# A change to a kernel

A Trainium2 kernel in raw Bass for eight cores. Each change is traced through the code before it is run; then its result is given, and at the end why.

## The inputs

From the reference program:

~~~python
D_MODEL = 1024
BATCH = 2
SEQ = 8192
DEPTH = 1
MIX_WIDTH = D_MODEL
ATTN_WIDTH = MIX_WIDTH // 2
SSM_WIDTH = MIX_WIDTH - ATTN_WIDTH
HEAD_DIM = 64
N_Q_HEADS = ATTN_WIDTH // HEAD_DIM
N_KV_HEADS = 2
KV_GROUP = N_Q_HEADS // N_KV_HEADS
WINDOW = 128
BLOCK = 128
ROPE_THETA = 500000.0
ROT_DIM = HEAD_DIM // 4
SSM_GROUP_CH = 16
N_SSM_GROUPS = SSM_WIDTH // SSM_GROUP_CH
SSM_STATE = 64
DT_MIN = 0.001
DT_MAX = 0.1
D_FF = 128 * ((8 * D_MODEL // 3 + 127) // 128)
CONV_WIDTH = 3
NORM_EPS = 1e-5
Q_COLS = N_Q_HEADS * HEAD_DIM
KV_COLS = N_KV_HEADS * HEAD_DIM
IN_COLS = Q_COLS + 2 * KV_COLS + SSM_WIDTH
MASK_VALUE = -1e30
def setup_inputs(seed: int = 0) -> dict:
    key = jax.random.key(seed)
    ks = jax.random.split(key, 28)
    f32 = jnp.float32
    nrm = lambda k, shape, s: jax.random.normal(k, shape, f32) * s
    gain = lambda k, shape: 1.0 + 0.01 * jax.random.normal(k, shape, f32)
    L_, G, P, C = DEPTH, N_SSM_GROUPS, SSM_STATE, SSM_GROUP_CH
    x = jax.random.normal(ks[0], (BATCH, SEQ, D_MODEL), f32)
    lam_im = math.pi * jnp.broadcast_to(jnp.arange(P, dtype=f32), (L_, G, P)) + 0.01 * jax.random.normal(ks[6], (L_, G, P), f32)
    log_step = jax.random.uniform(ks[7], (L_, G), f32, math.log(DT_MIN), math.log(DT_MAX))
    return {
        "x": x,
        "ln1_g": gain(ks[1], (L_, D_MODEL)),
        "w_in": nrm(ks[2], (L_, D_MODEL, IN_COLS), D_MODEL ** -0.5),
        "b_in": nrm(ks[3], (L_, IN_COLS), 0.02),
        "sinks": nrm(ks[4], (L_, N_Q_HEADS), 1.0),
        "lam_re": -0.5 + 0.01 * jax.random.normal(ks[5], (L_, G, P), f32),
        "lam_im": lam_im,
        "log_step": log_step,
        "ssm_b_re": nrm(ks[8], (L_, G, P, C), (2 * C) ** -0.5),
        "ssm_b_im": nrm(ks[9], (L_, G, P, C), (2 * C) ** -0.5),
        "ssm_c_re": nrm(ks[10], (L_, G, C, P), (2 * P) ** -0.5),
        "ssm_c_im": nrm(ks[11], (L_, G, C, P), (2 * P) ** -0.5),
        "ssm_d": nrm(ks[12], (L_, G, C), 1.0),
        "w_glu": nrm(ks[13], (L_, SSM_WIDTH, SSM_WIDTH), SSM_WIDTH ** -0.5),
        "b_glu": nrm(ks[14], (L_, SSM_WIDTH), 0.02),
        "g_attn": gain(ks[15], (L_, ATTN_WIDTH)),
        "g_ssm": gain(ks[16], (L_, SSM_WIDTH)),
        "w_out": nrm(ks[17], (L_, MIX_WIDTH, D_MODEL), MIX_WIDTH ** -0.5),
        "ln2_g": gain(ks[18], (L_, D_MODEL)),
        "w_up": nrm(ks[19], (L_, D_MODEL, 2 * D_FF), D_MODEL ** -0.5),
        "conv_w": nrm(ks[20], (L_, CONV_WIDTH, 2 * D_FF), CONV_WIDTH ** -0.5),
        "conv_b": nrm(ks[21], (L_, 2 * D_FF), 0.02),
        "w_down": nrm(ks[22], (L_, D_FF, D_MODEL), D_FF ** -0.5),
        "lnf_g": gain(ks[23], (D_MODEL,)),
    }
~~~

## The kernel

This version passes the check below. Parts that the changes do not touch are left out, as marked.

~~~python
import math
from contextlib import ExitStack
import numpy as np
import ml_dtypes
import concourse.bass as bass
import concourse.mybir as mybir
from concourse.bass_utils import run_bass_kernel_spmd
F32 = mybir.dt.float32
I32 = mybir.dt.int32
BF = mybir.dt.bfloat16
AF = mybir.ActivationFunctionType
ALU = mybir.AluOpType
AX = mybir.AxisListType
D = 1024
SEQ = 8192
QT = 2048
NH = 8
G = 32
DFF = 2816
NFC = DFF // 128
# ... lines 21 to 23 left out
NTOK = QT + 128
# ... lines 25 to 30 left out
    def up(self, name, event, by=1):
        self.n[name] = self.n.get(name, 0) + by
        self.value[name, event] = self.n[name]
        return by
    def of(self, name, event):
        return 1 if self.known is None else self.known.value[name, event]
    def last(self, name):
        return 1 if self.known is None else self.known.n[name]
SEMS = """consts memo w_in0 w_in1 w_in2 w_in3 w_in4 w_in5 w_vec w_pool x_in0 x_in1 x_in2 sq std rstd hn hn_tp hnT u_acc u_out z_zero
z_tp z_act z_vec acc rope_in0 rope_in1 rope_a rope_b rope_add v_out v_tiles
score masked mx neg expo esk esk_exp den rden pT pt0 pt1 pv att att_sq att_std att_rstd att_hn att_tp att_mix
ssm_in prep_v prep_a mul_a mul_b comb bx_tp lb kt kt_out t_zero t_put
# ... lines 43 to 50 stand in the diff
PH_P = "ssm_in prep_v prep_a mul_a mul_b comb bx_tp lb kt kt_out t_zero t_put".split()
PH_C = ("ang sin absv cos decay_arg decay coef bu_pre pre swap state st_copy bu rot_v sum_pool scan rot y_acc y_out gelu "
# ... lines 53 to 59 stand in the diff
def build_program(known):
    nc = bass.Bass("TRN2", target_bir_lowering=False)
    cnt = Counts(known)
    def din(name, shape, dt=F32):
        return nc.dram_tensor(name, list(shape), dt, kind="ExternalInput").ap()
    xw = din("xw", [NT, 128, D])
    xo_d = din("xo", [QT, D])
    xh_d = din("xh", [8, D])
    win = din("win", [15, 128, 8 * 128])
    ball_d = din("ball", [128, 11])
    bub_d = din("bub", [128, 512])
    g1_d = din("g1", [128, 8])
    ropec_d = din("ropec", [128, 2304])
    ropes_d = din("ropes", [128, 2304])
    mask_d = din("mask", [128, 512])
    sink_d = din("sinkb", [128, 8])
    flags_d = din("flags", [128, 4])
    identb_d = din("identb", [128, 128], BF)
    swapj_d = din("swapj", [128, 128])
    ones_d = din("onesm", [128, 128])
    lre_d = din("lre", [128, G])
    lim_d = din("lim", [128, G])
    lstep_d = din("lstep", [128, G])
    sgn_d = din("sgn", [128, 1])
    bs1_d = din("bs1", [128, G * 16])
    bs2_d = din("bs2", [128, G * 16])
    cs1_d = din("cs1", [128, G * 16])
    cs2_d = din("cs2", [128, G * 16])
    dsk_d = din("dsk", [128, G])
    jcol_d = din("jcol", [128, NJ])
    wglu_d = din("wglu", [512, 512])
# ... lines 91 to 97 stand in the diff
    wdown_d = din("wdown", [DFF, D])
    lnf_d = din("lnf", [128, D])
    out_d = nc.dram_tensor("out", [QT, D], F32, kind="ExternalOutput").ap()
    hs_d = nc.dram_tensor("hs", [QT, D], F32, kind="Internal").ap()
    gs_d = nc.dram_tensor("gs", [512, 8, NJ], F32, kind="Internal").ap()
    es = ExitStack()
    psum = es.enter_context(nc.psum_tensor("psum", [128, 8, 512], F32))
    ps = [psum[:, i, :] for i in range(8)]
    psb = [p.bitcast(BF) for p in ps]
    psumb = psum[:].rearrange("p a b -> p (a b)").bitcast(BF)
    sem = {s: es.enter_context(nc.semaphore(s)) for s in SEMS}
    def at(name, event):
        return sem[name], cnt.of(name, event)
    def end(name):
        return sem[name], cnt.last(name)
    def up(name, event, by=1):
        return sem[name], cnt.up(name, event, by)
    base = (nc.sbuf_base + 31) // 32 * 32
    top = [0]
    def f32(name, n):
        t = nc.alloc_sbuf_tensor_at(name, [128, n], F32, offset=base + 4 * top[0])
        top[0] += (n + 7) // 8 * 8
        return t[:]
    def bf(name, n):
        t = nc.alloc_sbuf_tensor_at(name, [128, n], BF, offset=base + 4 * top[0])
        top[0] += (n // 2 + 7) // 8 * 8
        return t[:]
    ident_b = bf("ident_b", 128)
# ... lines 126 to 129 left out
    sinkb = f32("sink_s", 8)
    ball = f32("ball_s", 11)
    bub = f32("bub_s", 512)
    g1 = f32("g1_s", 8)
    sgn = f32("sgn_s", 1)
    dsk = f32("dsk_s", G)
# ... lines 136 to 148 stand in the diff
    zf = zflat.bitcast(F32)
    yv = zf.rearrange("p (g t) -> p g t", g=G)
    yq = zf.rearrange("p (c w) -> p c w", c=4)
    ybq = zflat.rearrange("p (c w) -> p c w", c=4)
    YBO = 2 * 8 * NJ
    R_Q = top[0]
    qTt = bf("qT", 4 * 17 * 128).rearrange("p (c t) -> p c t", c=4)
    kTt = bf("kT", 18 * 128)
    Vt = bf("V", 18 * 128).rearrange("p (j n) -> p j n", j=18)
    R_A = top[0]
    winb = bf("winb", 8 * 1920).rearrange("p (c n) -> p c n", c=8)
    hnT = [bf(f"hnT{i}", 8 * 1024).rearrange("p (c t b) -> p c t b", c=8, t=8) for i in range(2)]
    xt = [f32(f"xt{i}", 1024) for i in range(3)]
    hnb = [bf(f"hnb{i}", 1024) for i in range(3)]
    ub = [bf(f"ub{i}", 8 * 512).rearrange("p (g t c) -> p g t c", g=G, t=8) for i in range(2)]
    vT = bf("vT", 1024).rearrange("p (n t b) -> p n t b", t=8, b=16)
# ... lines 165 to 169 left out
    top[0] = R_Q
    wst = [f32(f"wst{i}", 1024) for i in range(6)]
    top[0] = R_A
    mixT = bf("mixT", 8 * QT).rearrange("p (c t) -> p c t", c=8)
    mixH = bf("mixH", 64).rearrange("p (c t) -> p c t", c=8)
    R_B = top[0]
# ... lines 176 to 184 left out
    top[0] = R_Q
# ... lines 186 to 189 left out
    top[0] = R_B
# ... lines 191 to 206 left out
    top[0] = R_XB
    Cd = bf("Cd", 4096).rearrange("p (g n) -> p g n", g=G)
    top[0] = R_P
# ... lines 210 to 213 left out
    assert top[0] <= R_XB
    R_M = R_A + 4 * QT // 2
    top[0] = R_M
    bs1, bs2, cs1, cs2 = (f32(nm, 512).rearrange("p (g c) -> p g c", g=G) for nm in ["bs1_s", "bs2_s", "cs1_s", "cs2_s"])
    Kt = bf("Kt", G * 128).rearrange("p (g n) -> p g n", g=G)
    assert top[0] <= R_B - 32
    SSM_IN = [(pr["lre"], lre_d), (pr["lim"], lim_d), (pr["dt"], lstep_d)] + [
        (t.rearrange("p g c -> p (g c)"), d) for t, d in [(bs1, bs1_d), (bs2, bs2_d), (cs1, cs1_d), (cs2, cs2_d)]]
    top[0] = R_M
    D1 = f32("D1", 8 * 256).rearrange("p (g j) -> p g j", g=8)
    D2 = f32("D2", 8 * 256).rearrange("p (g j) -> p g j", g=8)
    top[0] = R_P
# ... lines 226 to 229 left out
    wv = f32("wv", 2 * NJ).rearrange("p (g j) -> p g j", g=2)
    P1 = [bf(f"P1{i}", 2 * NJ).rearrange("p (g j) -> p g j", g=2) for i in range(2)]
    P2 = [bf(f"P2{i}", 2 * NJ).rearrange("p (g j) -> p g j", g=2) for i in range(2)]
    AB = f32("AB", 16)
    st = f32("st", 8)
    assert top[0] <= 53215, top[0]
# ... lines 236 to 241 stand in the diff
    hn2H = bf("hn2H", 64).rearrange("p (c t) -> p c t", c=8)
    R_H = top[0]
    top[0] = R_B
    gsg = f32("gsg", 8 * 4 * NJ).rearrange("p (t c n) -> p t c n", t=8, c=4)
    grs = f32("grs", 8 * NJ).rearrange("p (t n) -> p t n", t=8)
    gx2 = [f32(f"gx2{i}", 4 * NJ).rearrange("p (c n) -> p c n", c=4) for i in range(2)]
    wstD = f32("wstD", 8 * 256).rearrange("p (c n) -> p c n", c=8)
    xt2 = [f32(f"xr{i}", 1024) for i in range(2)]
    ht2 = [f32(f"ht{i}", 1024) for i in range(2)]
    hb2 = [bf(f"hb{i}", 1024) for i in range(2)]
    st2 = [f32(f"st2{i}", 2) for i in range(2)]
    assert top[0] <= 53215, top[0]
    top[0] = R_Z
# ... lines 255 to 282 stand in the diff
    wout_v = wout_d.rearrange("(c p) n -> p c n", p=128)
    wd_v = wdown_d.rearrange("(f p) n -> p f n", p=128)
    def bc16(t):
        return t.unsqueeze(2).to_broadcast([128, G, 16])
    WCH = [(ch, i % 6) for i, ch in enumerate((6, 7, 8, 9, 4, 14, 0, 10, 1, 11, 2, 12, 3, 13, 5))]
# ... lines 288 to 293 left out
    def jobs_in_slot(i):
        w, t = divmod(i, 8)
# ... lines 296 to 303 left out
    def rope_cols(w, h, cj):
        if cj == 5:
            lo, nn, nt = (4 * h, 8, 4) if w > 5 else (0, 2, 8)
# ... lines 307 to 330 left out
    def pe(e):
# ... lines 332 to 339 left out
        def project_u(t):
            if t == 0:
                for ch in (6, 8):
                    e.wait_ge(*at("w_vec", ch))
                    e.wait_ge(*at("w_pool", ch + 1))
# ... lines 345 to 360 left out
        def project(w, kind, h, n):
            hn = hnT[w % 2]
            if kind == "r":
                cols, num = rope_cols(w, h, n)[0:2]
                for i, (s, ch) in enumerate((("rope_a", n), ("rope_b", 10 + n))):
# ... lines 366 to 370 left out
                    ins.then_inc(*up("acc", b))
            elif kind == "v":
# ... lines 373 to 377 left out
                ins.then_inc(*up("acc", b))
            else:
# ... lines 380 to 384 left out
                ins.then_inc(*up("acc", b))
# ... lines 386 to 398 left out
        def scores(n):
            for h in range(8):
                b0 = 64 * (h // 4)
# ... lines 402 to 473 left out
        for k in range(4):
# ... lines 475 to 484 left out
            e.matmul(ps[0][:, 0:8], swapj, AB[:, 8:16], start=True, stop=True).then_inc(*up("swap", k))
# ... lines 486 to 493 left out
        e.wait_ge(*end("w_glu"))
        def glu(t):
            for m in range(4):
                k = t * 4 + m
                if k >= 6:
                    e.wait_ge(*at("gate", k - 6))
# ... lines 500 to 502 left out
                ins.then_inc(*up("glu", k))
        glu(0)
        for t in range(8):
            if t + 1 < 8:
                glu(t + 1)
            e.wait_ge(*at("gsq", t))
            if t >= 2:
                e.wait_ge(*at("gms", t - 2))
            for kc in range(4):
                ins = e.matmul(ps[6 + t % 2][:, 0:NJ], onesm, gx2[t % 2][:, kc, :], start=(kc == 0), stop=(kc == 3))
            ins.then_inc(*up("gss", t))
        e.wait_ge(*end("w_out"))
        e.wait_ge(*end("mix_s"))
        e.wait_ge(*end("mix_h"))
        def oproj(n):
            for hf in range(2):
                if n > 0:
                    e.wait_ge(*at("res", (n - 1, hf)))
                for f in range(8):
                    if n == 0:
                        ins = e.matmul(ps[4 + hf][0:8, :], mixH[:, f, :], woutb[:, f, hf * 512:(hf + 1) * 512], start=(f == 0), stop=(f == 7))
                    else:
                        ins = e.matmul(ps[4 + hf], mixT[:, f, (n - 1) * 128:n * 128], woutb[:, f, hf * 512:(hf + 1) * 512], start=(f == 0), stop=(f == 7))
                ins.then_inc(*up("proj", (n, hf)))
        oproj(0)
        for n in range(17):
            if n + 1 < 17:
                oproj(n + 1)
            r = 8 if n == 0 else 128
            e.wait_ge(*at("res_hn", n))
            if n >= 2:
                e.wait_ge(*at("hn2T", n - 2))
            for c in range(8):
                ins = e.transpose(psb[6 + n % 2][:, c * r:(c + 1) * r], hb2[n % 2][0:r, c * 128:(c + 1) * 128], ident_b[0:r, 0:r])
# ... lines 537 to 572 stand in the diff
                for f in range(NFC):
                    ins = e.matmul(ps[(n % 2) * 2 + hf], actT[:, f, n * 128:(n + 1) * 128], wdb[:, f, hf * 512:(hf + 1) * 512], start=(f == 0), stop=(f == NFC - 1))
                ins.then_inc(*up("down", (n, hf)))
    def act(e):
        e.wait_ge(*end("consts"))
        e.wait_ge(*end("memo"))
        def square(t):
# ... lines 580 to 583 left out
            e.activation(hnb[s], xt[s], AF.Square, scale=1.0 / 32, accum_out=sst[s][:, 0:1]).then_inc(*up("sq", t))
            e.wait_ge(*at("sq", t))
            e.activation(sst[s][:, 1:2], sst[s][:, 0:1], AF.Sqrt, bias=epst).then_inc(*up("std", t))
        def turned(t):
            w = t // 8
            e.wait_ge(*at("hn_tp", t))
            if t >= 16:
                e.wait_ge(*at("u_acc", t - 16))
                if t % 8 == 0 and w - 2 in last_job:
                    e.wait_ge(*at("acc", last_job[w - 2]))
            e.activation(hnT[w % 2][:, :, t % 8, :], psb[6 + t % 2].rearrange("p (c t) -> p c t", c=8), AF.Copy).then_inc(*up("hnT", t))
        square(0)
        for i in range(NT + 1):
# ... lines 597 to 600 left out
            for w, c in z_slot(i):
                k = 4 * w + c
                if k % 2 == 0:
                    e.wait_ge(*at("z_tp", k))
                    e.activation(Z[:, c * 8:(c + 1) * 8, 1 + 128 * w:129 + 128 * w], psb[2].rearrange("p (g b) -> p g b", g=8),
                                 AF.Copy).then_inc(*up("z_act", k))
        for s in PH_A:
            e.wait_ge(*end(s))
        def expo(n):
# ... lines 610 to 612 left out
            for h in range(8):
                e.activation(pbf[n % 2][:, h, :], ssb[:, h, :], AF.Exp, bias=negm[:, h:h + 1],
                             accum_out=rsum[:, h:h + 1]).then_inc(*up("expo", (n, h)))
# ... lines 616 to 618 left out
        for n in range(17):
# ... lines 620 to 624 left out
            e.activation(ptb[:, 0:8, :], psb[4].rearrange("p (j q) -> p j q", j=8), AF.Copy).then_inc(*up("pt0", n))
            e.wait_ge(*at("att_sq", n))
            e.activation(arstd, ass, AF.Sqrt, bias=epst).then_inc(*up("att_std", n))
            e.wait_ge(*at("att_tp", n))
            src = psb[7][:, 0:512].rearrange("p (c t b) -> p c t b", c=4, b=16)
            if n == 0:
                e.activation(mixH[:, 0:4, :], src[:, :, :, 15], AF.Copy).then_inc(*up("att_mix", n))
# ... lines 632 to 643 left out
        e.activation(pr["R"], pr["a"], AF.Exp, scale=2048.0).then_inc(*up("prep_a", "R"))
        for nm, x, ab, s_, c_ in (("p", an9, ki9, pw[0][1], pw[0][0]), ("w", pr["th2"], pr["ab"], pr["fB"], pr["fA"])):
# ... lines 646 to 648 left out
            e.activation(c_, ab, AF.Sin, bias=halfpi, scale=-1.0).then_inc(*up("prep_a", ("cos", nm)))
        for i, dst in enumerate((LBx, LB[2], LB[1], LB[0])):
            for hf in range(2):
                k = 2 * i + hf
                e.wait_ge(*at("bx_tp", k))
                e.activation(dst[:, hf * 16:(hf + 1) * 16, :], psumb[:, hf * 2048:(hf + 1) * 2048].rearrange("p (g n) -> p g n", g=16),
                             AF.Copy).then_inc(*up("lb", k))
        for g4 in range(8):
            e.wait_ge(*at("kt", g4))
            e.activation(Kt[0:16, g4 * 4:(g4 + 1) * 4, :], ps[4 + g4 % 4][0:16, :].rearrange("p (g n) -> p g n", g=4),
                         AF.Copy).then_inc(*up("kt_out", g4))
        for s in PH_P:
            e.wait_ge(*end(s))
        def tables(k):
# ... lines 663 to 670 left out
            e.activation(C1[i], C1[i], AF.Sin, bias=halfpi, scale=-1.0).then_inc(*up("cos", k))
# ... lines 672 to 681 left out
        def gate(t):
            for m in range(4):
                k = t * 4 + m
                e.wait_ge(*at("glu", k))
                e.activation(gsg[:, t, m, :], ps[k % 6][:, 0:NJ], AF.Sigmoid, bias=bglu[:, m:m + 1]).then_inc(*up("gate", k))
        gate(0)
        for t in range(8):
            if t + 1 < 8:
                gate(t + 1)
            e.wait_ge(*at("gated", t))
            if t >= 2:
                e.wait_ge(*at("gss", t - 2))
            e.activation(gx2[t % 2], gsg[:, t, :, :], AF.Square, scale=512.0 ** -0.5).then_inc(*up("gsq", t))
        e.wait_ge(*at("gms", 7))
# ... lines 696 to 701 stand in the diff
        for n in range(17):
            if n + 1 < 17:
                root2(n + 1)
            e.wait_ge(*at("res_tp", n))
            if n == 0:
                e.activation(hn2H, psb[6][:, 0:64].rearrange("p (c t) -> p c t", c=8), AF.Copy).then_inc(*up("hn2T", n))
            else:
                e.activation(hn2T[:, :, (n - 1) * 128:n * 128], psb[6 + n % 2].rearrange("p (c t) -> p c t", c=8),
# ... lines 710 to 749 stand in the diff
        e.wait_ge(*end("consts"))
        def weight(ch, s):
            e.wait_ge(*at(f"w_in{s}", ch))
            e.tensor_tensor(winb[:, :, ch * 128:(ch + 1) * 128], wst[s].rearrange("p (c n) -> p c n", c=8),
                            g1.unsqueeze(2).to_broadcast([128, 8, 128]), ALU.mult).then_inc(*up("w_vec", ch))
        def norm(t):
# ... lines 756 to 760 left out
        def u_out(t):
# ... lines 762 to 765 left out
            e.scalar_tensor_tensor(ub[w % 2][:, :, t % 8, :], bub.rearrange("p (g c) -> p g c", g=G), flags[:, w // 2:w // 2 + 1],
                                   ps[t % 2].rearrange("p (g c) -> p g c", g=G), ALU.mult, ALU.add).then_inc(*up("u_out", t))
        def rope(w, h, cj):
# ... lines 769 to 780 left out
            for s, ps_b, dst, bias, tab in (("rope_a", b, tA, ball[:, cj:cj + 1], c_), ("rope_b", b + 1, tB, ball[:, 5 + cj:6 + cj], s_)):
                e.wait_ge(*at("acc", ps_b))
# ... lines 783 to 785 left out
                e.scalar_tensor_tensor(o, x, bias, tab, ALU.add, ALU.mult).then_inc(*up(s, (w, h, cj)))
        for ch in (6, 8):
            weight(ch, {6: 0, 8: 2}[ch])
        norm(0)
        for i in range(NT + 1):
# ... lines 791 to 800 left out
            for w, kind, h, n in jobs_in_slot(i):
                if kind == "r":
                    rope(w, h, n)
                elif kind == "v":
                    b = acc_at["v_out", (w, h)]
                    e.wait_ge(*at("acc", b))
# ... lines 807 to 809 left out
                    e.tensor_scalar(dst.rearrange("p n t b -> p t n b"), ps[4 + b % 2][:, 0:num].rearrange("p (t n b) -> p t n b", t=nt, b=16),
                                    ball[:, 10:11], None, ALU.add).then_inc(*up("v_out", (w, h)))
                else:
                    b = acc_at["v_tiles", (w, h)]
                    e.wait_ge(*at("acc", b))
# ... lines 815 to 818 left out
        def softmax(n):
            mk = maskt[:, 0:256] if n == 1 else maskt[:, 256:512]
            for k in range(4):
# ... lines 822 to 824 left out
                e.scalar_tensor_tensor(ssb[:, 2 * k:2 * k + 2, :], ps[k].rearrange("p (h k) -> p h k", h=2), 0.125,
                                       mk.unsqueeze(1).to_broadcast([128, 2, 256]), ALU.mult, ALU.add).then_inc(*up("masked", (n, k)))
# ... lines 827 to 833 left out
            e.tensor_tensor(esk, sinkb, negm, ALU.add).then_inc(*up("esk", n))
            e.wait_ge(*at("esk_exp", n))
            e.tensor_tensor(den, rsum, esk, ALU.add).then_inc(*up("den", n))
# ... lines 837 to 839 left out
        for n in range(17):
# ... lines 841 to 853 left out
            e.scalar_tensor_tensor(attb, att, 1.0 / 512, att, ALU.mult, ALU.mult, accum_out=ass).then_inc(*up("att_sq", n))
# ... lines 855 to 863 left out
        def step(ins, event=None):
# ... lines 865 to 928 left out
        for i in range(14):
# ... lines 930 to 935 left out
            if i < 8:
                if i >= 2:
                    e.wait_ge(*at("bx_tp", i - 2))
                e.tensor_tensor(xb[i % 2], x1, second(i), ALU.add if i in (2, 3) else ALU.subtract).then_inc(*up("comb", i))
# ... lines 940 to 949 left out
        def angles(k):
# ... lines 951 to 960 left out
            e.scalar_tensor_tensor(x, ki.bitcast(I32), -TWO_PI, x, ALU.mult, ALU.add).then_inc(*up("ang", (k, 2)))
            e.wait_ge(*at("ang", (k, 2)))
            e.tensor_scalar(x, x, PI, -PI, ALU.min, ALU.max).then_inc(*up("ang", (k, 3)))
        def earlier(k):
# ... lines 965 to 970 left out
            for gi in range(8):
                e.wait_ge(*at("bu_pre", (k, gi // 2)))
                F = ps[gi // 2][:, gi % 2 * 256:gi % 2 * 256 + 256]
                for i, dd in enumerate((D1, D2)):
# ... lines 975 to 977 left out
                    e.scalar_tensor_tensor(junk, F, 1.0, dd[:, gi, ::-1], ALU.mult, ALU.mult,
                                           accum_out=AB[:, 8 * i + gi:8 * i + gi + 1]).then_inc(*up("pre", (k, gi, i)))
            e.wait_ge(*at("swap", k))
            e.scalar_tensor_tensor(st, ps[0][:, 0:8], sgn[:, 0:1], AB[:, 0:8], ALU.mult, ALU.add).then_inc(*up("state", k))
            e.wait_ge(*at("state", k))
        def rotate(q):
# ... lines 984 to 986 left out
            e.tensor_tensor(tm1[q % 2], ps[q % 2].rearrange("p (g j) -> p g j", g=2), C1[i][:, 2 * j:2 * j + 2, 1:NJ], ALU.mult).then_inc(*up("rot_v", (q, 0)))
# ... lines 988 to 990 left out
            e.tensor_tensor(tm2, ps[2 + q % 2].rearrange("p (g j) -> p g j", g=2), S1[i][:, 2 * j:2 * j + 2, 1:NJ], ALU.mult).then_inc(*up("rot_v", (q, 1)))
        def scan(q):
# ... lines 993 to 998 left out
            for n in range(2):
                g = 2 * q + n
                e.tensor_tensor_scan(wv[:, n, 1:NJ], p["rho8"][:, g:g + 1].to_broadcast([128, 256]), tm1[q % 2][:, n, :], st[:, 2 * j + n:2 * j + n + 1],
                                     ALU.mult, ALU.add).then_inc(*up("scan", (q, n)))
# ... lines 1003 to 1008 left out
        def y_out(q):
            for j in range(2):
                g = 2 * q + j
                e.wait_ge(*at("y_acc", (q, j)))
                e.scalar_tensor_tensor(yv[:, g, 0:NJ], Z[:, g, 768:1025], dsk[:, g:g + 1], ps[4 + (q % 2) * 2 + j][:, 0:NJ],
                                       ALU.mult, ALU.add).then_inc(*up("y_out", (q, j)))
# ... lines 1015 to 1030 left out
        def mean(t):
            e.wait_ge(*at("gss", t))
            e.tensor_copy(grs[:, t, :], ps[6 + t % 2][:, 0:NJ]).then_inc(*up("gms", t))
        for t in range(8):
            e.wait_ge(*at("gate", 4 * t + 3))
            e.tensor_tensor(gsg[:, t, :, :], gsg[:, t, :, :], yq[:, :, t * NJ:(t + 1) * NJ], ALU.mult).then_inc(*up("gated", t))
# ... lines 1037 to 1039 left out
        e.wait_ge(*at("gstd", "all"))
        for t in range(8):
            e.reciprocal(grs[:, t, :], grs[:, t, :]).then_inc(*up("grs", t))
# ... lines 1043 to 1045 left out
        e.tensor_tensor(mixH[:, 4:8, :], gsg[:, :, :, 0].rearrange("p t c -> p c t"),
                        grs[:, :, 0].unsqueeze(1).to_broadcast([128, 4, 8]), ALU.mult).then_inc(*up("mix_h", "all"))
        def resid(n):
            s = n % 2
            r = 8 if n == 0 else 128
            e.wait_ge(*at(f"xr_in{s}", n))
            if n >= 2:
                e.wait_ge(*at(f"hs_out{s}", n - 2) if n > 2 else at("res_hn", 0))
                e.wait_ge(*at("res_tp", n - 2))
            for hf in range(2):
# ... lines 1056 to 1093 stand in the diff
        for n in range(16):
            s = n % 2
            e.wait_ge(*at(f"hr_in{s}", n))
            if n >= 2:
                e.wait_ge(*at(f"out_w{s}", n - 2))
            for hf in range(2):
# ... lines 1100 to 1108 stand in the diff
            e.scalar_tensor_tensor(ob[s], ob[s], st3[s][:, 1:2], lnf, ALU.mult, ALU.mult).then_inc(*up("fin_out", n))
    def normed(e, t):
        e.wait_ge(*at("grs", t))
        e.tensor_tensor(mixT.rearrange("p c (j t) -> p c j t", t=8)[:, 4:8, :, t], gsg[:, t, :, 1:NJ],
                        grs[:, t, 1:NJ].unsqueeze(1).to_broadcast([128, 4, 256]), ALU.mult).then_inc(*up("mix_s", t))
    def pool(e):
        e.wait_ge(*end("consts"))
        for ch, s in WCH:
            if ch in (6, 8):
                continue
            e.wait_ge(*at(f"w_in{s}", ch))
            e.tensor_tensor(winb[:, :, ch * 128:(ch + 1) * 128], wst[s].rearrange("p (c n) -> p c n", c=8),
                            g1.unsqueeze(2).to_broadcast([128, 8, 128]), ALU.mult).then_inc(*up("w_pool", ch))
        e.memset(Z[:, :, 0:1], 0.0).then_inc(*up("z_zero", "all"))
        for i in range(NT + 1):
            for w, kind, h, n in jobs_in_slot(i):
                if kind != "r":
                    continue
# ... lines 1127 to 1130 left out
                e.tensor_tensor(dst.rearrange("p n t b -> p t n b"), a, b, ALU.add).then_inc(*up("rope_add", (w, h, n)))
# ... lines 1132 to 1135 left out
        e.memset(TT, 0.0).then_inc(*up("t_zero", "all"))
# ... lines 1137 to 1146 left out
        for k in range(4):
            for q in range(4 * k, 4 * k + 4):
                e.wait_ge(*at("rot_v", (q, 1)))
                e.tensor_tensor(tm1[q % 2], tm1[q % 2], tm2, ALU.add).then_inc(*up("sum_pool", q))
            if k > 0:
                widen(e, k - 1)
        widen(e, 3)
        for s in PH_C:
            e.wait_ge(*end(s))
        for hf in range(2):
            e.wait_ge(*at("wg_in", ("g", hf)))
            e.tensor_copy(wglub[:, :, hf * 256:(hf + 1) * 256], wstD[:, 0:4, :]).then_inc(*up("w_glu", hf))
# ... lines 1159 to 1169 stand in the diff
                      yq[:, k, 0:8 * NJ].rearrange("p (t n) -> p t n", t=8)).then_inc(*up("y_bf", k))
    def v4(t):
        return t.rearrange("p (g t c) -> p g t c", g=16, t=8)
    def factors(i, second):
        gs = slice(i % 2 * 16, i % 2 * 16 + 16)
        k = i // 2
# ... lines 1176 to 1181 left out
    def sp(e):
        for dst, src in CONSTS[0:4]:
            e.dma_start(out=dst, in_=src).then_inc(*up("consts", "all", 16))
# ... lines 1185 to 1189 left out
        def wload(i):
            ch, s = WCH[i]
# ... lines 1192 to 1194 left out
            e.dma_start(out=wst[s], in_=win[ch]).then_inc(*up(f"w_in{s}", ch, 16))
# ... lines 1196 to 1199 left out
        for dst, src in CONSTS[4:]:
            e.dma_start(out=dst, in_=src).then_inc(*up("consts", "all", 16))
# ... lines 1202 to 1213 left out
        for dst, src in SSM_IN:
            e.dma_start(out=dst, in_=src).then_inc(*up("ssm_in", "all", 16))
        e.wait_ge(*end("kt_out"))
        e.wait_ge(*end("t_zero"))
        for s in range(8):
            e.dma_start(out=TT[s * 16:(s + 1) * 16, :, s * 16:128], in_=Kt[0:16, :, 0:128 - s * 16]).then_inc(*up("t_put", "all", 16))
# ... lines 1220 to 1225 left out
                e.dma_start(out=dst[t], in_=yv[t * 16:(t + 1) * 16, 8 * k:8 * k + 8, 0:NJ]).then_inc(*up("g_out", k, 16))
            e.wait_ge(*at("g_out", k))
            e.dma_start(out=yq[:, k, 0:8 * NJ], in_=gs_d[128 * k:128 * k + 128].rearrange("c t n -> c (t n)")).then_inc(*up("y_in", k, 16))
        for s in PH_C:
            e.wait_ge(*end(s))
        for hf in range(2):
# ... lines 1232 to 1237 stand in the diff
        def rload(n):
            if n >= 2:
                e.wait_ge(*at("res", (n - 2, 1)))
            if n == 0:
                e.dma_start(out=xt2[0][0:8], in_=xh_d).then_inc(*up("xr_in0", n, 16))
            else:
                e.dma_start(out=xt2[n % 2], in_=xo_d[(n - 1) * 128:n * 128, :]).then_inc(*up(f"xr_in{n % 2}", n, 16))
        for n in range(17):
            rload(n)
            if n > 0:
                e.wait_ge(*at("res", (n, 1)))
                e.dma_start(out=hs_d[(n - 1) * 128:n * 128, :], in_=ht2[n % 2]).then_inc(*up(f"hs_out{n % 2}", n, 16))
        for s in PH_D:
            e.wait_ge(*end(s))
        for fc in range(NFC):
# ... lines 1253 to 1265 stand in the diff
            e.dma_start(out=hr[n % 2], in_=hs_d[n * 128:(n + 1) * 128, :]).then_inc(*up(f"hr_in{n % 2}", n, 16))
            if n >= 1:
                e.wait_ge(*at("fin_out", n - 1))
                e.dma_start(out=out_d[(n - 1) * 128:n * 128, :], in_=ob[(n - 1) % 2]).then_inc(*up(f"out_w{(n - 1) % 2}", n - 1, 16))
        e.wait_ge(*at("fin_out", 15))
        e.dma_start(out=out_d[15 * 128:16 * 128, :], in_=ob[1]).then_inc(*up("out_w1", 15, 16))
        e.wait_ge(*end("out_w0"))
        e.wait_ge(*end("out_w1"))
# ... lines 1274 to 1290 left out
def _host_inputs(inp):
# ... lines 1292 to 1295 left out
    def pcol(v):
        return np.ascontiguousarray(np.asarray(v, f32).reshape(-1, 128).T)
# ... lines 1298 to 1316 left out
    shared = dict(
# ... lines 1318 to 1322 left out
    sinks = np.asarray(inp["sinks"], f32)[0]
    shared["sinkb"] = np.ascontiguousarray(np.broadcast_to(sinks[None, :], (128, 8))).astype(f32)
    lre = np.asarray(inp["lam_re"], f32)[0].T
    lim = np.asarray(inp["lam_im"], f32)[0].T
    shared["lre"] = np.ascontiguousarray(np.concatenate([lre, lre], 0))
    shared["lim"] = np.ascontiguousarray(np.concatenate([lim, lim], 0))
    shared["lstep"] = np.ascontiguousarray(np.broadcast_to(np.asarray(inp["log_step"], f32)[0][None, :], (128, G))).astype(f32)
    shared["sgn"] = np.concatenate([-np.ones((64, 1), f32), np.ones((64, 1), f32)], 0)
    bre = np.asarray(inp["ssm_b_re"], f32)[0].transpose(1, 0, 2).reshape(64, G * 16)
    bim = np.asarray(inp["ssm_b_im"], f32)[0].transpose(1, 0, 2).reshape(64, G * 16)
    shared["bs1"] = np.ascontiguousarray(np.concatenate([bre, bim], 0))
    shared["bs2"] = np.ascontiguousarray(np.concatenate([bim, bre], 0))
    cre = np.asarray(inp["ssm_c_re"], f32)[0].transpose(2, 0, 1).reshape(64, G * 16)
    cim = np.asarray(inp["ssm_c_im"], f32)[0].transpose(2, 0, 1).reshape(64, G * 16)
    shared["cs1"] = np.ascontiguousarray(np.concatenate([cre, cim], 0))
    shared["cs2"] = np.ascontiguousarray(np.concatenate([cim, cre], 0))
    dsk = np.asarray(inp["ssm_d"], f32)[0].T
    shared["dsk"] = np.ascontiguousarray(np.tile(dsk, (8, 1)))
    shared["jcol"] = np.ascontiguousarray(np.broadcast_to(np.arange(257, dtype=f32)[None, :], (128, 257)))
    shared["wglu"] = np.ascontiguousarray(np.asarray(inp["w_glu"], f32)[0])
# ... lines 1343 to 1349 stand in the diff
    shared["cw"] = np.ascontiguousarray(cwv.T.reshape(44, 128, 3).transpose(1, 0, 2).reshape(128, 132))
    shared["cb"] = pcol(inp["conv_b"][0])
    shared["wdown"] = np.ascontiguousarray(np.asarray(inp["w_down"], f32)[0])
    shared["lnf"] = np.ascontiguousarray(np.broadcast_to(np.asarray(inp["lnf_g"], f32)[None, :], (128, D))).astype(f32)
    perm = (np.arange(16)[None, :] * 8 + np.arange(8)[:, None]).reshape(-1)
# ... lines 1355 to 1358 left out
    m_gen = np.where(band, 0.0, -1e30).astype(f32)
    m_first = np.where(band & (kj >= 128), 0.0, -1e30).astype(f32)
# ... lines 1361 to 1365 left out
    for c in range(8):
        b, q = divmod(c, 4)
        xwv = np.zeros((8, 1024, D), f32)
# ... lines 1369 to 1383 left out
        for b0 in (0, 64):
# ... lines 1385 to 1394 left out
def kernel(**inputs):
# ... lines 1396 to 1399 left out
    res = run_bass_kernel_spmd(nc, maps, core_ids=list(range(8)))
# ... lines 1401 to 1405 left out
~~~

## The check

Each version is built for the chip and then run in the instruction-level simulator with its race detector on. The run must end, and the outputs must be finite and agree with the reference within bounds. A version can fail by a data race, a semaphore race, a deadlock, NaN or inf, wrong values, a read of memory that it has not written, or a refusal by the build. The simulator fills memory that was never written with NaN and refuses most reads of bytes that still belong to an earlier tile.

## Change 1, to the kernel above

~~~diff
--- before.py
+++ after.py
@@ -43,8 +43,8 @@
 ang sin absv cos decay_arg decay coef bu_pre pre swap state st_copy bu rot_v sum_pool scan rot y_acc y_out gelu g_out y_in y_bf
 wg_in w_glu w_out glu gate gated gsq gss gms gstd grs mix_s mix_h xr_in0 xr_in1 proj res res_sq res_std
 res_rstd res_hn res_tp hn2T hs_out0 hs_out1
-wu_in wu halo up up_halo_out up_out conv_g conv_v silu act_out
-lnf_in wd_in0 wd_in1 wd_pool wd_act hr_in0 hr_in1 down fin fin_sq fin_std fin_rstd fin_out out_w0 out_w1""".split()
+wu_in wu halo halo_out up evac tap halo_tap silu act_out wd_in wd
+lnf_in hr_in0 hr_in1 down fin fin_sq fin_std fin_rstd fin_out out_w0 out_w1""".split()
 PH_A = "w_vec w_pool sq std rstd hn hn_tp hnT u_acc u_out z_zero z_tp z_act z_vec acc rope_a rope_b rope_add v_out v_tiles".split()
 PH_B = ("score masked mx neg expo esk esk_exp den rden pT pt0 pt1 pv att att_sq att_std att_rstd att_hn "
         "att_tp att_mix").split()
@@ -53,7 +53,7 @@
         "g_out y_in y_bf").split()
 PH_D = ("w_glu w_out glu gate gated gsq gss gms gstd grs mix_s mix_h proj res res_sq res_std "
         "res_rstd res_hn res_tp hn2T hs_out0 hs_out1").split()
-PH_E = "wu halo up up_halo_out up_out conv_g conv_v silu act_out".split()
+PH_E = "wu halo halo_out up evac tap halo_tap silu act_out wd".split()
 NT = 64
 NZ = 1026
 NJ = 257
@@ -91,7 +91,7 @@
     bglu_d = din("bglu", [128, 4])
     wout_d = din("wout", [D, D])
     gmix_d = din("gmix", [128, 8])
-    g2_d = din("g2", [128, 8])
+    g2_d = din("g2", [128, D])
     wup_d = din("wup", [NFC, 128, 8 * 256])
     cw_d = din("cw", [128, 44 * 3])
     cb_d = din("cb", [128, 44])
@@ -136,13 +136,12 @@
     jcol = f32("jcol_s", NJ)
     bglu = f32("bglu_s", 4)
     gmix = f32("gmix_s", 8)
-    g2 = f32("g2_s", 8)
     cw = f32("cw_s", 132)
     cb = f32("cb_s", 44)
     halfpi = f32("halfpi", 1)
     epst = f32("epst", 1)
     CONSTS = [(ident_b, identb_d), (g1, g1_d), (flags, flags_d), (bub, bub_d), (ball, ball_d), (swapj, swapj_d), (onesm, ones_d), (maskt, mask_d), (sinkb, sink_d), (sgn, sgn_d), (dsk, dsk_d),
-              (jcol, jcol_d), (bglu, bglu_d), (gmix, gmix_d), (g2, g2_d), (cw, cw_d), (cb, cb_d)]
+              (jcol, jcol_d), (bglu, bglu_d), (gmix, gmix_d), (cw, cw_d), (cb, cb_d)]
     R_Z = top[0]
     zflat = bf("Z", G * NZ)
     Z = zflat.rearrange("p (g t) -> p g t", g=G)
@@ -236,6 +235,7 @@
     top[0] = R_Q
     woutb = bf("woutb", 8 * D).rearrange("p (c n) -> p c n", c=8)
     wglub = bf("wglub", 4 * 512).rearrange("p (c n) -> p c n", c=4)
+    g2 = f32("g2_s", D)
     assert top[0] <= R_A
     top[0] = R_B
     hn2T = bf("hn2T", 8 * QT).rearrange("p (c t) -> p c t", c=8)
@@ -255,28 +255,23 @@
     actT = bf("actT", NFC * QT).rearrange("p (f t) -> p f t", f=NFC)
     assert top[0] <= R_A
     top[0] = R_H
+    wdb = bf("wdb", NFC * D).rearrange("p (f n) -> p f n", f=NFC)
+    assert top[0] <= 53215, top[0]
+    top[0] = R_A
+    accg = [f32(f"accg{i}", 512) for i in range(3)]
+    accv = [f32(f"accv{i}", 512) for i in range(3)]
     wus = f32("wus", 8 * 256).rearrange("p (c n) -> p c n", c=8)
     wub = [bf(f"wub{i}", 8 * 256).rearrange("p (c n) -> p c n", c=8) for i in range(2)]
-    Gb = [f32("Gb0", QT + 2), None]
-    Vb = [f32("Vb0", QT + 2), None]
-    assert top[0] <= 53215, top[0]
-    top[0] = R_A
-    Gb[1] = f32("Gb1", QT + 2)
-    Vb[1] = f32("Vb1", QT + 2)
-    accg = f32("accg", QT)
-    accv = f32("accv", QT)
+    wds = f32("wds", D)
+    hcol = [f32(f"hcol{i}", 4) for i in range(2)]
     assert top[0] <= R_B
     top[0] = R_B
-    wdb = bf("wdb", NFC * D).rearrange("p (f n) -> p f n", f=NFC)
-    wds = [f32(f"wds{i}", 2 * D).rearrange("p (f n) -> p f n", f=2) for i in range(2)]
     lnf = f32("lnf_s", D)
-    assert top[0] <= 53215, top[0]
-    top[0] = R_A
     hr = [f32(f"hr{i}", D) for i in range(2)]
     ob = [f32(f"ob{i}", D) for i in range(2)]
     osq = bf("osq", D)
     st3 = [f32(f"st3{i}", 2) for i in range(2)]
-    assert top[0] <= R_B
+    assert top[0] <= R_H
     flag2 = flags[:, 2:3]
     cw3 = cw.rearrange("p (c k) -> p c k", k=3)
     wglu_v = wglu_d.rearrange("(c p) n -> p c n", p=128)
@@ -537,36 +532,30 @@
             ins.then_inc(*up("res_tp", n))
         for s in PH_D:
             e.wait_ge(*end(s))
-        for fc in range(NFC):
-            w = wub[fc % 2]
+        def halo(fc):
             e.wait_ge(*at("wu", fc))
+            if fc > 0:
+                e.wait_ge(*at("tap", (4 * fc - 3, 0, 1)))
             for gv in range(2):
-                wc = slice(gv * 128, (gv + 1) * 128)
-                if fc > 0:
-                    e.wait_ge(*at("up_halo_out", (fc - 1, gv)))
                 for dc in range(8):
-                    ins = e.matmul(ps[4 + gv][:, 0:2], w[:, dc, wc], hn2H[:, dc, 6:8], start=(dc == 0), stop=(dc == 7))
-                ins.then_inc(*up("halo", (fc, gv)))
-                for tc in range(4):
-                    if tc >= 2:
-                        e.wait_ge(*at("up_out", (fc, gv, tc - 2)))
-                    elif fc > 0:
-                        e.wait_ge(*at("up_out", (fc - 1, gv, tc + 2)))
-                    for dc in range(8):
-                        ins = e.matmul(ps[gv * 2 + tc % 2], w[:, dc, wc], hn2T[:, dc, tc * 512:(tc + 1) * 512], start=(dc == 0), stop=(dc == 7))
-                    ins.then_inc(*up("up", (fc, gv, tc)))
+                    ins = e.matmul(ps[0][:, 2 * gv:2 * gv + 2], wub[fc % 2][:, dc, gv * 128:(gv + 1) * 128], hn2H[:, dc, 6:8], start=(dc == 0), stop=(dc == 7))
+            ins.then_inc(*up("halo", fc))
+        halo(0)
+        for k in range(4 * NFC):
+            fc, c = divmod(k, 4)
+            if c == 3 and fc + 1 < NFC:
+                halo(fc + 1)
+            for gv in range(2):
+                if k >= 4:
+                    e.wait_ge(*at("tap", (k - 3 if c < 3 else k - 4, gv, 1)))
+                if c == 0 and gv == 0:
+                    e.wait_ge(*at("halo_out", fc))
+                for dc in range(8):
+                    ins = e.matmul(ps[4 * gv + c], wub[fc % 2][:, dc, gv * 128:(gv + 1) * 128], hn2T[:, dc, c * 512:(c + 1) * 512], start=(dc == 0), stop=(dc == 7))
+                ins.then_inc(*up("up", (k, gv)))
         for s in PH_E:
             e.wait_ge(*end(s))
         for n in range(16):
-            if n == 0:
-                for f2 in range(NFC // 2):
-                    e.wait_ge(*at("wd_pool" if f2 % 2 == 0 else "wd_act", f2))
-                    for hf in range(2):
-                        for f in (2 * f2, 2 * f2 + 1):
-                            ins = e.matmul(ps[hf], actT[:, f, 0:128], wdb[:, f, hf * 512:(hf + 1) * 512], start=(f == 0), stop=(f == NFC - 1))
-                        if f2 == NFC // 2 - 1:
-                            ins.then_inc(*up("down", (0, hf)))
-                continue
             for hf in range(2):
                 if n >= 2:
                     e.wait_ge(*at("fin", (n - 2, hf)))
@@ -696,6 +685,10 @@
         e.activation(grs, grs, AF.Sqrt, bias=epst).then_inc(*up("gstd", "all"))
         def root2(n):
             r = 8 if n == 0 else 128
+            e.wait_ge(*at("res", (n, 1)))
+            if n >= 2:
+                e.wait_ge(*at("res_tp", n - 2))
+            e.activation(hb2[n % 2][0:r], ht2[n % 2][0:r], AF.Square, scale=1.0 / 32, accum_out=st2[n % 2][0:r, 0:1]).then_inc(*up("res_sq", n))
             e.wait_ge(*at("res_sq", n))
             e.activation(st2[n % 2][0:r, 1:2], st2[n % 2][0:r, 0:1], AF.Sqrt, bias=epst[0:r]).then_inc(*up("res_std", n))
         root2(0)
@@ -710,40 +703,40 @@
                              AF.Copy).then_inc(*up("hn2T", n))
         for s in PH_D:
             e.wait_ge(*end(s))
-        def wu(fc):
-            e.wait_ge(*at("wu_in", fc))
+        def evac(k):
+            fc, c = divmod(k, 4)
+            for gv, acc in enumerate((accg, accv)):
+                ch = fc + gv * NFC
+                e.wait_ge(*at("up", (k, gv)))
+                if k >= 3:
+                    e.wait_ge(*at("act_out", k - 3))
+                e.activation(acc[k % 3], ps[4 * gv + c], AF.Identity, bias=cb[:, ch:ch + 1], scale=cw3[:, ch, 2:3]).then_inc(*up("evac", (k, gv)))
+        def silu(k):
+            e.wait_ge(*at("tap", (k, 0, 1)))
+            e.activation(accg[k % 3], accg[k % 3], AF.Silu).then_inc(*up("silu", k))
+        def halo_out(fc):
+            e.wait_ge(*at("halo", fc))
             if fc >= 2:
-                e.wait_ge(*at("up", (fc - 2, 1, 3)))
-            for dc in range(8):
-                ins = e.activation(wub[fc % 2][:, dc, :], wus[:, dc, :], AF.Copy, scale=g2[:, dc:dc + 1])
-            ins.then_inc(*up("wu", fc))
-        def silu(fc):
-            e.wait_ge(*at("conv_g", (fc, 2)))
-            e.activation(Gb[fc % 2][:, 2:QT + 2], accg, AF.Silu).then_inc(*up("silu", fc))
-        wu(0)
-        for fc in range(NFC):
-            if fc + 1 < NFC:
-                wu(fc + 1)
-            for gv in range(2):
-                d = Gb[fc % 2] if gv == 0 else Vb[fc % 2]
-                e.wait_ge(*at("halo", (fc, gv)))
-                if fc >= 2:
-                    e.wait_ge(*(at("act_out", fc - 2) if gv == 0 else at("conv_v", (fc - 2, 2))))
-                e.activation(d[:, 0:2], ps[4 + gv][:, 0:2], AF.Copy, scale=flag2).then_inc(*up("up_halo_out", (fc, gv)))
-                for tc in range(4):
-                    e.wait_ge(*at("up", (fc, gv, tc)))
-                    e.activation(d[:, 2 + tc * 512:2 + (tc + 1) * 512], ps[gv * 2 + tc % 2], AF.Copy).then_inc(*up("up_out", (fc, gv, tc)))
-            if fc >= 1:
-                silu(fc - 1)
-        silu(NFC - 1)
+                e.wait_ge(*at("halo_tap", (fc - 2, 1, 1)))
+            e.activation(hcol[fc % 2], ps[0][:, 0:4], AF.Copy, scale=flag2).then_inc(*up("halo_out", fc))
+        halo_out(0)
+        for k in range(4 * NFC):
+            evac(k)
+            if k >= 1:
+                silu(k - 1)
+            if k % 4 == 2 and k // 4 + 1 < NFC:
+                halo_out(k // 4 + 1)
+        silu(4 * NFC - 1)
         for s in PH_E:
             e.wait_ge(*end(s))
-        for f2 in range(1, NFC // 2, 2):
-            e.wait_ge(*at("wd_in1", f2))
-            e.activation(wdb[:, 2 * f2:2 * f2 + 2, :], wds[1], AF.Copy).then_inc(*up("wd_act", f2))
         for n in range(16):
+            s = n % 2
+            e.wait_ge(*at("fin", (n, 1)))
+            if n > 0:
+                e.wait_ge(*at("fin_sq", n - 1))
+            e.activation(osq, ob[s], AF.Square, scale=1.0 / 32, accum_out=st3[s][:, 0:1]).then_inc(*up("fin_sq", n))
             e.wait_ge(*at("fin_sq", n))
-            e.activation(st3[n % 2][:, 1:2], st3[n % 2][:, 0:1], AF.Sqrt, bias=epst).then_inc(*up("fin_std", n))
+            e.activation(st3[s][:, 1:2], st3[s][:, 0:1], AF.Sqrt, bias=epst).then_inc(*up("fin_std", n))
     def dve(e):
         e.memset(halfpi, 0.5 * PI).then_inc(*up("memo", "halfpi"))
         e.memset(epst, EPS).then_inc(*up("memo", "epst"))
@@ -1056,38 +1049,37 @@
                 cols = slice(hf * 512, (hf + 1) * 512)
                 e.wait_ge(*at("proj", (n, hf)))
                 e.tensor_tensor(ht2[s][0:r, cols], ps[4 + hf][0:r, :], xt2[s][0:r, cols], ALU.add).then_inc(*up("res", (n, hf)))
-            e.wait_ge(*at("res", (n, 1)))
-            e.scalar_tensor_tensor(hb2[s][0:r], ht2[s][0:r], 1.0 / D, ht2[s][0:r], ALU.mult, ALU.mult, accum_out=st2[s][0:r, 0:1]).then_inc(*up("res_sq", n))
-            e.wait_ge(*at("res_sq", n))
             e.wait_ge(*at("res_std", n))
             e.reciprocal(st2[s][0:r, 1:2], st2[s][0:r, 1:2]).then_inc(*up("res_rstd", n))
             e.wait_ge(*at("res_rstd", n))
-            e.tensor_scalar(hb2[s][0:r], ht2[s][0:r], st2[s][0:r, 1:2], None, ALU.mult).then_inc(*up("res_hn", n))
+            e.scalar_tensor_tensor(hb2[s][0:r], ht2[s][0:r], st2[s][0:r, 1:2], g2[0:r], ALU.mult, ALU.mult).then_inc(*up("res_hn", n))
+        e.wait_ge(*at("wg_in", "g2"))
         for n in range(17):
             resid(n)
         for s in PH_D:
             e.wait_ge(*end(s))
-        def fin(fc):
-            e.wait_ge(*at("silu", fc))
-            e.wait_ge(*at("conv_v", (fc, 2)))
-            e.tensor_tensor(actT[:, fc, :], Gb[fc % 2][:, 2:QT + 2], accv, ALU.mult).then_inc(*up("act_out", fc))
-        def conv(fc):
+        pflat = psum[:].rearrange("p a b -> p (a b)")
+        def taps(k, gv):
+            fc, c = divmod(k, 4)
+            ch = fc + gv * NFC
+            a = (accg, accv)[gv][k % 3]
+            b0 = 2048 * gv + 512 * c
+            e.wait_ge(*at("evac", (k, gv)))
+            if c == 0:
+                h = hcol[fc % 2][:, 2 * gv:2 * gv + 2]
+                e.wait_ge(*at("halo_out", fc))
+                e.scalar_tensor_tensor(a[:, 0:2], h, cw3[:, ch, 0:1], a[:, 0:2], ALU.mult, ALU.add).then_inc(*up("halo_tap", (fc, gv, 0)))
+                e.wait_ge(*at("halo_tap", (fc, gv, 0)))
+                e.scalar_tensor_tensor(a[:, 0:1], h[:, 1:2], cw3[:, ch, 1:2], a[:, 0:1], ALU.mult, ALU.add).then_inc(*up("halo_tap", (fc, gv, 1)))
+                e.wait_ge(*at("halo_tap", (fc, gv, 1)))
+            for i in range(2):
+                lo = i + 1 if c == 0 else 0
+                e.scalar_tensor_tensor(a[:, lo:512], pflat[:, b0 + lo - i - 1:b0 + 511 - i], cw3[:, ch, 1 - i:2 - i], a[:, lo:512],
+                                       ALU.mult, ALU.add).then_inc(*up("tap", (k, gv, i)))
+                e.wait_ge(*at("tap", (k, gv, i)))
+        for k in range(4 * NFC):
             for gv in range(2):
-                src, acc, name = (Gb[fc % 2], accg, "conv_g") if gv == 0 else (Vb[fc % 2], accv, "conv_v")
-                ch = fc + gv * NFC
-                e.wait_ge(*at("up_out", (fc, gv, 3)))
-                if gv == 1 and fc > 0:
-                    e.wait_ge(*at("act_out", fc - 1))
-                e.tensor_scalar(acc, src[:, 2:QT + 2], cw3[:, ch, 2:3], cb[:, ch:ch + 1], ALU.mult, ALU.add).then_inc(*up(name, (fc, 0)))
-                e.wait_ge(*at(name, (fc, 0)))
-                e.scalar_tensor_tensor(acc, src[:, 1:QT + 1], cw3[:, ch, 1:2], acc, ALU.mult, ALU.add).then_inc(*up(name, (fc, 1)))
-                e.wait_ge(*at(name, (fc, 1)))
-                e.scalar_tensor_tensor(acc, src[:, 0:QT], cw3[:, ch, 0:1], acc, ALU.mult, ALU.add).then_inc(*up(name, (fc, 2)))
-        for fc in range(NFC):
-            if fc >= 1:
-                fin(fc - 1)
-            conv(fc)
-        fin(NFC - 1)
+                taps(k, gv)
         for s in PH_E:
             e.wait_ge(*end(s))
         e.wait_ge(*end("lnf_in"))
@@ -1100,9 +1092,6 @@
                 cols = slice(hf * 512, (hf + 1) * 512)
                 e.wait_ge(*at("down", (n, hf)))
                 e.tensor_tensor(ob[s][:, cols], ps[s * 2 + hf], hr[s][:, cols], ALU.add).then_inc(*up("fin", (n, hf)))
-            e.wait_ge(*at("fin", (n, 1)))
-            e.scalar_tensor_tensor(osq, ob[s], 1.0 / D, ob[s], ALU.mult, ALU.mult, accum_out=st3[s][:, 0:1]).then_inc(*up("fin_sq", n))
-            e.wait_ge(*at("fin_sq", n))
             e.wait_ge(*at("fin_std", n))
             e.reciprocal(st3[s][:, 1:2], st3[s][:, 1:2]).then_inc(*up("fin_rstd", n))
             e.wait_ge(*at("fin_rstd", n))
@@ -1159,11 +1148,27 @@
         for hf in range(4):
             e.wait_ge(*at("wg_in", ("o", hf)))
             e.tensor_tensor(woutb[:, :, hf * 256:(hf + 1) * 256], wstD, gmix.unsqueeze(2).to_broadcast([128, 8, 256]), ALU.mult).then_inc(*up("w_out", hf))
-        for s in PH_D + PH_E:
-            e.wait_ge(*end(s))
-        for f2 in range(0, NFC // 2, 2):
-            e.wait_ge(*at("wd_in0", f2))
-            e.tensor_copy(wdb[:, 2 * f2:2 * f2 + 2, :], wds[0]).then_inc(*up("wd_pool", f2))
+        for s in PH_D:
+            e.wait_ge(*end(s))
+        def weight_up(fc):
+            e.wait_ge(*at("wu_in", fc))
+            if fc >= 2:
+                e.wait_ge(*at("up", (4 * fc - 5, 1)))
+            e.tensor_copy(wub[fc % 2], wus).then_inc(*up("wu", fc))
+        def weight_down(f):
+            e.wait_ge(*at("wd_in", f))
+            e.tensor_copy(wdb[:, f, :], wds).then_inc(*up("wd", f))
+        weight_up(0)
+        weight_up(1)
+        for k in range(4 * NFC):
+            fc, c = divmod(k, 4)
+            if c == 0:
+                weight_down(fc)
+            if c == 1 and 0 < fc < NFC - 1:
+                weight_up(fc + 1)
+            e.wait_ge(*at("silu", k))
+            e.wait_ge(*at("tap", (k, 1, 1)))
+            e.tensor_tensor(actT[:, fc, c * 512:(c + 1) * 512], accg[k % 3], accv[k % 3], ALU.mult).then_inc(*up("act_out", k))
     def widen(e, k):
         e.wait_ge(*at("y_in", k))
         e.tensor_copy(ybq[:, k, YBO:YBO + 8 * 258].rearrange("p (t n) -> p t n", t=8)[:, :, 0:NJ],
@@ -1232,6 +1237,7 @@
             if hf:
                 e.wait_ge(*at("w_glu", hf - 1))
             e.dma_start(out=wstD[:, 0:4, :], in_=wglu_v[:, :, hf * 256:(hf + 1) * 256]).then_inc(*up("wg_in", ("g", hf), 16))
+        e.dma_start(out=g2, in_=g2_d).then_inc(*up("wg_in", "g2", 16))
         for hf in range(4):
             e.wait_ge(*(at("w_out", hf - 1) if hf else at("w_glu", 1)))
             e.dma_start(out=wstD, in_=wout_v[:, :, hf * 256:(hf + 1) * 256]).then_inc(*up("wg_in", ("o", hf), 16))
@@ -1253,13 +1259,12 @@
             if fc:
                 e.wait_ge(*at("wu", fc - 1))
             e.dma_start(out=wus.rearrange("p c n -> p (c n)"), in_=wup_d[fc]).then_inc(*up("wu_in", fc, 16))
+            if fc:
+                e.wait_ge(*at("wd", fc - 1))
+            e.dma_start(out=wds, in_=wd_v[:, fc, :]).then_inc(*up("wd_in", fc, 16))
         for s in PH_E:
             e.wait_ge(*end(s))
         e.dma_start(out=lnf, in_=lnf_d).then_inc(*up("lnf_in", "all", 16))
-        for f2 in range(NFC // 2):
-            if f2 >= 2:
-                e.wait_ge(*at("wd_pool" if f2 % 2 == 0 else "wd_act", f2 - 2))
-            e.dma_start(out=wds[f2 % 2], in_=wd_v[:, 2 * f2:2 * f2 + 2, :]).then_inc(*up(f"wd_in{f2 % 2}", f2, 16))
         for n in range(16):
             if n >= 2:
                 e.wait_ge(*at("fin", (n - 2, 1)))
@@ -1343,7 +1348,7 @@
     shared["bglu"] = pcol(inp["b_glu"][0])
     shared["wout"] = np.ascontiguousarray(np.asarray(inp["w_out"], f32)[0])
     shared["gmix"] = pcol(np.concatenate([np.asarray(inp["g_attn"], f32)[0], np.asarray(inp["g_ssm"], f32)[0]]))
-    shared["g2"] = pcol(inp["ln2_g"][0])
+    shared["g2"] = np.ascontiguousarray(np.broadcast_to(np.asarray(inp["ln2_g"], f32)[0][None, :], (128, D))).astype(f32)
     wu = np.asarray(inp["w_up"], f32)[0].reshape(8, 128, 2, NFC, 128)
     shared["wup"] = np.ascontiguousarray(wu.transpose(3, 1, 0, 2, 4).reshape(NFC, 128, 2048))
     cwv = np.asarray(inp["conv_w"], f32)[0]
~~~

### Trace

1. The diff, in its order.
   - SEMS, PH_E: `up_halo_out up_out conv_g conv_v` and the split `wd_*` names go; `evac tap halo_tap halo_out wd_in wd` come.
   - `g2_d` becomes [128, D]; `g2` leaves CONSTS and sits after `wglub`.
   - Layout: `wdb` at R_H; `accg/accv` (3 each), `wus`, `wub`, `wds`, `hcol` at R_A; `lnf`, `hr`, `ob`, `osq`, `st3` at R_B.
   - PE: `halo` in bank 0, `up` in bank 4*gv+c; the n==0 down case goes.
   - ACT: squares for res and fin, `evac`, `silu`, `halo_out`.
   - DVE: `taps` read PSUM directly; `res_hn` multiplies by `g2`.
   - Pool: `weight_up`, `weight_down`, the product into `actT`.
   - SP: a `g2` DMA on `wg_in`; `wd_in` beside `wu_in`. Host: `g2` broadcast over rows.

2. Space, in 4-byte words. R_Q to R_A holds 4352+1152+1152 = 6656; `woutb` 4096 + `wglub` 1024 + `g2` 1024 = 6144 fits. At R_A: 1536+1536+2048+2048+1024+16 = 8208, against R_B−R_A = 8192+32 = 8224. `wdb` ends at R_B+8224+11264 = R_B+19488. The constants come to about 1904 if left-out lines 126 to 129 hold only flags, swapj, onesm and maskt; then R_Q is 18320, R_A 24976, R_B 33200 and the end 52688 ≤ 53215, 2108 bytes spare. At R_B: 1024+4096+512+16 is below 8224. No refusal shows.

3. Overlaps. `actT` (22528 words from R_Z) reaches into `g2`, but Pool writes `actT` after waiting on all of PH_D, which holds `res_hn`, the last reader of `g2`. `lnf` and `hr` overlay `hn2T`; their DMAs follow `end(PH_E)`, `up` included. These close.

4. PSUM reuse. Does PE overwrite a bank still being read? Chunk k uses bank c, and for c>0 the taps read back up to two columns into bank c−1. So bank c is last read by `taps(k+1)` when c<3, else by `taps(k)`. PE waits `at("tap", (k - 3 if c < 3 else k - 4, gv, 1))`: k=4 waits tap 1, k=7 waits tap 3, k=87 waits tap 83. Each tap follows its `evac`, so ACT is done as well. ACT on chunk k+1 touches bank c+1 while DVE touches c and c−1. Closed.

5. Bank 0 halo. `halo(fc+1)` precedes chunk 4fc+3 and waits `tap(4*fc+1, 0, 1)`, the last reader of bank 0. `up(4fc+4, 0)` waits `halo_out(fc+1)`. The second `start=True` clears bits after the gv=0 group has finished; the Trainium skill's PSUM page says only bits are cleared, not data. Values survive.

6. Convolution values. Evac gives w2·u+bias. For c=0 the taps add u[0:511]·w1 into a[1:512] and u[0:510]·w0 into a[2:512]; the halo adds h·w0 into a[0:2] and h[1]·w1 into a[0]. For c=1, i=1, source `b0-2:b0+510` has 512 columns. Lengths and taps agree, and each step waits for the previous one.

7. Accumulator slots. `evac(3)` reuses slot 0 after `act_out(0)`; `silu(k)` waits tap (k,0,1); Pool waits `silu` and tap (k,1,1). `hcol` reuse waits `halo_tap(fc-2,1,1)`. Ordered.

8. Deadlock in the weights? Pool runs weight_up 0 and 1, then down 0 at k=0, down 1 at k=4, up 2 at k=5. SP issues wu 0, wd 0, wu 1 (after wu 0), wd 1 (after wd 0), wu 2 (after wu 1), wd 2 (after wd 1). `weight_up(2)` waits up(3,1), the last use of `wub[0]`. At k=4fc+2 ACT waits `halo(fc+1)`, which needs `wu(fc+1)`, done by Pool at k=4fc+1 before its silu wait. The chain moves. `wu_in` and `wd_in` each have one DMA in flight, since the next waits on the consumer of the last.

9. ACT squares. `root2(n)` waits `res(n,1)` and `res_tp(n-2)` before writing `hb2`; DVE overwrites it after `res_std`. `root2(n+1)` comes before the `hn2T` copy of n, but PE issues `oproj(n+1)` before its wait on `res_hn(n)`, so no cycle. The fin square waits `fin(n,1)`; `ob[s]` is rewritten in place after `fin_rstd`, and by the next round's add only after `out_w`. Closed.

10. The `g2` DMA. SP's lines: for hf=1, `e.wait_ge(*at("w_glu", hf - 1))`, then the wglu load with `up("wg_in", ("g", hf), 16)`; directly after, `e.dma_start(out=g2, in_=g2_d).then_inc(*up("wg_in", "g2", 16))`. No wait stands between them. Values: ("g",0)=16, ("g",1)=32, "g2"=48, ("o",0)=64. Can the wait at 32 be met by the wrong increments? Pool waits `at("wg_in", ("g", hf))` with hf=1, that is ≥32, then reads `wstD`. By then 16 has come from g0, since g1 waited for `w_glu` 0. The next 16 can be a mixture of g1's and g2's engine increments.

11. Does queue order close it? Both are issued by SP. The Trainium skill's DMA page says completion is not FIFO per issuing engine, that each engine posts its own +1, and that two DMAs in flight on one semaphore let a wait pass before the first has landed; one semaphore per in-flight slot is its rule. Before the change each `wg_in` DMA waited for the consumer of the last, so only one was in flight; of the other streams with more than one in flight, some are split (`xr_in0/1`, `hs_out0/1`, `x_in0..2`). Nothing printed orders g2 after g1.

12. The other `wg_in` waits: ("o",0) is issued after `w_glu` 1, yet g2 may still be in flight, so the DVE wait at 48 and Pool's at 64 share the stream too. A count of 64 needs every increment; 48 can mix g2 with o0. The same defect again.

13. Weighing: PSUM, slots, space, values and deadlock close. The `wg_in` wait for 32 can be met by increments of either of two unordered DMAs on every schedule, a condition the detector is built to report. The forecast is a semaphore race at `wg_in`, with the early read of `wstD` as its consequence.

Verdict before the run: it fails with a semaphore race (chance of passing: 10 in 100).

### Result

The version failed with a semaphore race.

~~~text
SemaphoreRace: Pool (I-13266) waits for semaphore $188 wg_in >= 32, which can be met by SP (I-13989) (incremented it to 32) and also by SP (I-13990) (incremented it to 48): on hardware the wait may pass after either.
~~~

## Trying a fix

Step 10 found this fault. Pool I-13266 is the wait for event ("g", 1), `wg_in` >= 32; SP I-13989 loads that half of `wstD`, and SP I-13990 is the `g2` load counted to 48. Step 12's waits at 48 and 64 share the stream.

~~~diff
--- before.py
+++ after.py
@@ -42,5 +42,5 @@
 ssm_in prep_v prep_a mul_a mul_b comb bx_tp lb kt kt_out t_zero t_put
 ang sin absv cos decay_arg decay coef bu_pre pre swap state st_copy bu rot_v sum_pool scan rot y_acc y_out gelu g_out y_in y_bf
-wg_in w_glu w_out glu gate gated gsq gss gms gstd grs mix_s mix_h xr_in0 xr_in1 proj res res_sq res_std
+wg_in g2_in w_glu w_out glu gate gated gsq gss gms gstd grs mix_s mix_h xr_in0 xr_in1 proj res res_sq res_std
 res_rstd res_hn res_tp hn2T hs_out0 hs_out1
 wu_in wu halo halo_out up evac tap halo_tap silu act_out wd_in wd
@@ -1054,5 +1054,5 @@
             e.wait_ge(*at("res_rstd", n))
             e.scalar_tensor_tensor(hb2[s][0:r], ht2[s][0:r], st2[s][0:r, 1:2], g2[0:r], ALU.mult, ALU.mult).then_inc(*up("res_hn", n))
-        e.wait_ge(*at("wg_in", "g2"))
+        e.wait_ge(*at("g2_in", "all"))
         for n in range(17):
             resid(n)
@@ -1238,5 +1238,5 @@
                 e.wait_ge(*at("w_glu", hf - 1))
             e.dma_start(out=wstD[:, 0:4, :], in_=wglu_v[:, :, hf * 256:(hf + 1) * 256]).then_inc(*up("wg_in", ("g", hf), 16))
-        e.dma_start(out=g2, in_=g2_d).then_inc(*up("wg_in", "g2", 16))
+        e.dma_start(out=g2, in_=g2_d).then_inc(*up("g2_in", "all", 16))
         for hf in range(4):
             e.wait_ge(*(at("w_out", hf - 1) if hf else at("w_glu", 1)))
~~~

With `g2_in` holding only the gain load, every `wg_in` load again follows the Pool use of the previous one, and DVE waits for its own full 16. The change removed eight semaphore names and added six, so one more still leaves fewer than the passing version had. The wait chain gains no cycle. The remaining risk is a fault later in the rewritten convolution, or a space total resting on left-out lines, though the traced slots and banks close. Chance of passing: 86 in 100.

The patched version passed the check.

The pass confirms that the `wg_in` waits now have one possible source each and that the separate `g2_in` count is accepted; it was not run on a chip. The text before the patch calls I-13989 the load of a half of `wstD`; the half is one of `wglu`'s columns, and both halves go through the same `wstD[:, 0:4, :]`. The patch cures the fault without adding order: the g2 load still overlaps the `w_glu` and `w_out` loads, and all of the change stays. It gives up one more semaphore. Nothing else in the printed lines needs the same mending.

## Why change 1 failed

For a wait for at least a count of DMA increments, an increment that it did not count is safe only when it is ordered after the wait or after the increments that the wait counted. The g2 load's increments were ordered after neither. Before the change, each load on `wg_in` waited for the consumer of the one before, which gave that order.

A chip could be harmed too: Pool could copy `wstD` into `wglub` before the hf=1 load has landed. The Trainium skill's DMA page reports stale reads of this kind on trn2; this kernel was not run there.

The trace in hindsight. The forecast was right, by the right cause. Steps 10 and 11 decided it, and both hold. Step 12's further mixing, the 48 wait with ("o",0), was not reported, but follows from the same lines and goes with the repair. The sums in step 2 recount: 6144 of 6656, 8208 of 8224, 19488 past R_B. Its total of 52688 rests on a guess at left-out lines 126 to 129. The pass of the patched version settles in the simulator the doubts over space, bank reuse, accumulator slots and weight order, since the patch leaves those lines alone.

To carry over. When a change adds a DMA to a semaphore that already counts other DMAs, look at each wait that does not count the new one: the new increments must be ordered after that wait, for example by waiting for its consumer before the issue, or after the increments that the wait counts. A wait for the total of all of them needs neither. Issue from the same queue does not order their increments.
